# A change to a kernel

A Trainium2 kernel in raw Bass. Each change is traced through the code before it is run; then its result is given, and at the end why.

## The inputs

From the reference program:

~~~python
D_MODEL = 2048
BATCH = 1
SEQ = 256
DEPTH = 1
SSM_WIDTH = D_MODEL // 2
SSM_GROUP = 16
SSM_GROUPS = SSM_WIDTH // SSM_GROUP
SSM_STATE = 64
DT_MIN = 0.001
DT_MAX = 0.1
ATTN_HEADS = 8
HEAD_DIM = 128
ATTN_WIDTH = ATTN_HEADS * HEAD_DIM
MOBA_BLOCK = 256
MOBA_TOPK = 3
Q_BLOCK = 128
REL_BUCKETS = 32
REL_MAX_DIST = 128
D_FF = 4 * D_MODEL
N_MOD = 6
EPS = 1e-6
NEG_INF = -1e30
IN_WIDTH = SSM_WIDTH + 3 * ATTN_WIDTH + 2 * D_MODEL
D_RNN = 2048
N_RNN_BLOCKS = 8
RNN_BLOCK = D_RNN // N_RNN_BLOCKS
CONV_WIDTH = 4
LRU_C = 8.0
N_Q_HEADS = 32
N_KV_HEADS = 4
HEAD_DIM_2 = 64
Q_GROUP = N_Q_HEADS // N_KV_HEADS
WINDOW = 128
ATTN_BLOCK = 128
ROPE_THETA = 10000.0
D_FF_2 = 4 * D_MODEL
RMS_EPS = 1e-6
NEG_INF_2 = -1e30
IN_SPLITS = (D_RNN, D_RNN, N_Q_HEADS * HEAD_DIM_2, N_KV_HEADS * HEAD_DIM_2, N_KV_HEADS * HEAD_DIM_2, D_MODEL, D_MODEL)
IN_OFFSETS = tuple(int(o) for o in np.cumsum(IN_SPLITS)[:-1])
D_IN = int(sum(IN_SPLITS))
_drawn_inputs = setup_inputs
def setup_inputs(seed=0):
    out = dict(first_inputs(seed))
    for name, value in second_inputs(seed + 1).items():
        if name != "x":
            out[name + "_2"] = value
    return out
def setup_inputs(seed=0):
    import zlib
    import numpy as np
    out = dict(_drawn_inputs(seed))
    spreads = {}
    factors = {'rel_bias': 2.681,
     'norm_mix_g': 8.0,
     'ssm_a_re': 64.0,
     'ssm_a_im': 64.0,
     'ssm_log_dt': 64.0,
     'ssm_b_re': 64.0,
     'ssm_b_im': 64.0,
     'ssm_c_re': 64.0,
     'ssm_c_im': 64.0,
     'b_glu': 35.349,
     'norm_mlp_g': 5.078,
     'b_rg_a_2': 61.472,
     'b_rg_x_2': 8.0,
     'attn_sinks_2': 4.004,
     'conv_b_2': 3.519}
    for name, (base, spread) in spreads.items():
        noise = np.random.default_rng([zlib.crc32(name.encode()), seed]).standard_normal(out[name].shape)
        drawn = base * np.exp(spread * noise) if base else spread * noise
        out[name] = __import__('jax').numpy.asarray(drawn.astype(out[name].dtype))
    for name, factor in factors.items():
        out[name] = (out[name] * factor).astype(out[name].dtype)
    return out
~~~

## The kernel

This version passes the check below. Parts that the changes do not touch are left out, as marked.

~~~python
from contextlib import ExitStack
import math
import numpy as np
import concourse.bass as bass
from concourse import mybir
from concourse.alu_op_type import AluOpType as ALU
F32 = mybir.dt.float32
F32R = mybir.dt.float32r
I32 = mybir.dt.int32
ACT = mybir.ActivationFunctionType
AX = mybir.AxisListType.X
P = 128
T = 256
D = 2048
NEG = -1e30
RAWN = 4
SPN = 4
LOOK = 3
# ... lines 19 to 25 stand in the diff
NEARLY = NTAKEN + 3
TAKEN = {33: 0} | {36 + n * 27 // (NTAKEN - 1): n + 1 for n in range(NTAKEN - 1)}
EARLY = {31: (0,)} | {a - 3: (n,) for a, n in TAKEN.items() if n} | {61 + n: (NTAKEN + n,) for n in range(3)}
NWIDE = 56
NXN = 16
SSM0 = 24
MAGIC = 12582912.0
TWO_PI = 2.0 * math.pi
GELU_C = 0.7978845608028654
GELU_A = 0.044715
def two_pi_parts():
    c1 = np.float32(6.28125)
    c2 = np.float32(np.round((TWO_PI - float(c1)) * 2.0 ** 21) / 2.0 ** 21)
    c3 = np.float32(TWO_PI - float(c1) - float(c2))
    return float(c1), float(c2), float(c3)
C1, C2, C3 = two_pi_parts()
def bucket_of(n):
    if n < 16:
        return n
    v = np.log(np.float32(n) / np.float32(16)) / np.float32(math.log(128 / 16)) * np.float32(16)
    return min(16 + int(np.float32(v)), 31)
def constants():
    ident = np.eye(P, dtype=np.float32)
    hot = np.zeros((32, 384), np.float32)
    neg = np.zeros((8, 384), np.float32)
# ... lines 51 to 56 left out
    inv = np.float32(10000.0) ** (-np.arange(0, 64, 2, dtype=np.float32) / np.float32(64))
    part = np.zeros((P, 4), np.float32)
    par = (np.arange(P) // 16) % 2
    part[:, 1] = (par == 0)
    part[:, 2] = (par == 1)
    q, k = np.arange(P)[:, None], np.arange(P)[None, :]
    mask = np.concatenate([np.where(k > q, 0.0, NEG), np.where(k <= q, 0.0, NEG)], 1).astype(np.float32)
    return {"c_ident": ident, "c_hot": hot, "c_neg": neg, "c_part": part, "c_flip": ident[::-1], "c_mask": mask, "c_same": np.tile(np.eye(32, dtype=np.float32), (4, 4)),
            "c_freq": np.tile(inv.astype(np.float32), (P, 1))}
# ... lines 66 to 71 left out
class Points:
    def __init__(self, sem, *names):
        self.sem = sem
        self.value = {name: i + 1 for i, name in enumerate(names)}
# ... lines 76 to 89 left out
class Panel:
    def __init__(self, name, i, first, units, nk, operand, ready, freed, by_token=False):
        self.name, self.i, self.first, self.units, self.nk = name, i, first, units, nk
# ... lines 93 to 96 left out
        self.ids = list(range(first, first + units))
# ... lines 98 to 114 left out
def build(nc, I, out, scr_x, scr_b):
    with ExitStack() as ctx:
        program(nc, ctx, I, out, scr_x, scr_b)
def program(nc, ctx, I, out, scr_x, scr_b):
    def sb(name, shape, dt=F32):
        return ctx.enter_context(nc.sbuf_tensor(name, shape, dt))
    def sem(name):
        return ctx.enter_context(nc.semaphore(name))
# ... lines 123 to 139 left out
    aacc = sb("aacc", [P, 1024])
    PS = ctx.enter_context(nc.psum_tensor("PS", [P, 8, 512], F32))
    def fv(off, n):
        return F[:, off:off + n]
# ... lines 144 to 148 left out
    Q, K, V, BH, AW, GLT, XR, FFR = 10240, 12288, 14336, 16384, 18432, 20880, 10240, 0
    XC, Q2, KK, VN, ROT, GW, AWK2, GT, O = 0, 4096, 14336, 15360, 16384, 17408, 20480, 14336, 4096
    X2 = 21504
# ... lines 152 to 156 left out
    bnat, bsr = fv(X2, 2048), F[:, BB:BB + 1024].rearrange("p (q c t) -> p q c t", q=16, c=2)
    X3, u3, xr3, xc3, O3 = f3(XT, 16), f3(U, 8), f3(XR, 16), f3(XC, 16), f3(O, 16)
# ... lines 159 to 169 left out
    cact, A1, A2, hbg, spc, hba, hbx, eps = (dcol(i) for i in range(8))
# ... lines 171 to 174 left out
    st1, sd1, rt1 = (der[:, 14, o:o + 2] for o in (2, 4, 6))
    diag1 = fv(U, 256)
    sq4, sd4, rt4, sqw, diag4 = pw[:, 0, 6:8], pw[:, 0, 8:10], pw[:, 0, 10:12], pw[:, 1, 8:16], rstd[:, :]
    var4, bias4, rsf, sqs = pw[:, 0, 0:2], pw[:, 0, 2:4], pw[:, 0, 4:6], pw[:, 1, 0:8]
    mag, ec, es, fr, fi = (pv(i) for i in range(5))
    dt_, th_, a_, b_, c_, d_, g_ = (pv(i) for i in range(5, 12))
    ec2, es2, ar, ai, mag2, fr2, fi2 = dt_, th_, a_, b_, c_, d_, g_
    quad = lambda o, n=HALF: F[:, o:o + 4 * n].rearrange("p (e c n) -> p e c n", e=2, c=2)
    dmat = fv(SW, 256).rearrange("p (f m) -> p f m", f=8)
    zz_ = [quad(SW + 256), quad(SW + 768)]
    sv_ = [quad(SW + 1280, HALF + 1), quad(SW + 1796, HALF + 1)]
    sv_ += [RF[:, 12288 + 516 * i:12804 + 516 * i].rearrange("p (e c n) -> p e c n", e=2, c=2) for i in range(2)]
    ALONE = 6
    sv_of = lambda m: sv_[m % 2 if m < ALONE else m % 4]
    ptmp2 = quad(SW + 2560)
# ... lines 190 to 195 stand in the diff
    xh_ = [RF[:, 10240:11264], RF[:, 11264:12288], *ct2_]
    half_sum = lambda i: RF[:, 8192 + 1024 * i:9216 + 1024 * i] if i < 2 else RF[:, 10240 + 1024 * i:11264 + 1024 * i]
    pairs_bu = PS[:, 4:6, 0:T].rearrange("p e (c n) -> p e c n", c=2)
    ebase = (GB, E0)
    def etable(ft):
        o = ebase[ft // 4] + ft % 4 * 512
        return f3(o, 4, HALF), f3(o + 2048, 4, HALF)
    def e_at(ft):
        return e_done, ft // 4 + 1
    sqt, strip = fv(2048, 1024), lambda q: fv(2048 + (q % 6) * T, T)
    sumt = fv(3072, 256)
    ss2, r1 = fv(8960, 256), fv(8704, 256)
    awv = F[:, AW:AW + 3 * 772].rearrange("p (r n) -> p r n", r=3)
    SCALE1 = 128.0 ** -0.5
    aw2 = F[:, 17408:17408 + 2 * 1600].rearrange("p (r n) -> p r n", r=2)
    pos, nz, zz = (fv(ROT + i * 256, 256) for i in (1, 2, 3))
    cosb, sinb, whole = (fv(ROT + i * 64, 64) for i in range(3))
    pos_col, freq = fv(ROT + 192, 2), fv(8448, 32)
    RC, RT = 21504, 22528
    Ot, Xt = (F[:, o:o + 4096].rearrange("p (i n) -> p i n", i=2) for o in (O, 14336))
    Of = Ot
    gplb, og3 = fv(18432, 2048), fv(3072, 1024).rearrange("p (i n) -> p i n", i=2)
    msk, sink = fv(8192, 256), fv(8576, 32)
    gA, gM, gX, gY = fv(GW, 1024), fv(GW + 1024, 1024), fv(GW + 2048, 1024), fv(9216, 1024)
    g3 = lambda v, k=4: v.rearrange("p (k n) -> p k n", k=k)
    nb = lambda v, k=4: v.unsqueeze(1).broadcast_to([P, k, T])
    h, h_b, yg, ys, ya, mg, h2, hid = (Operand(R, *b) for b in ((0, 1), (1,), (2,), (0,), (3,), (1, 2), (0, 3), (1, 2)))
# ... lines 223 to 229 stand in the diff
    x_saved, bias_saved, out_saved = sem("x_saved"), sem("bias_saved"), sem("out_saved")
    v_own, a_own, g_own = sem("v_own"), sem("a_own"), sem("g_own")
    vt, at, gt_ = Tally(), Tally(), Tally()
    v_once = Points(sem("v_once"), "ones", "eps", "eps2", "cact", "ldt", "mag_arg", "angle", "turn", "turn2", "f", "f2",
                    "bias", "row0", "gfp", "rstd1", "ct2", "ga0", "ga1", "ga2", "A2", "rstd2", "angle2", "rope", "lam", "spc", "ss2", "rstd3", "r1", "y", "sum4", "rstd4",
                    "bias4", "biasf", "rstdf0", "rstdf1")
    a_once = Points(sem("a_once"), "th", "cols", "dt", "mag", "sin", "b", "std1", "part0", "part1", "part2", "part3", "part4", "std2", "sin2", "lam", "std3", "std3b",
                    "std4", "stdf0", "stdf1")
    p_once = Points(sem("p_once"), "c", "cols", "b", "bias", "stat1", "stat2", "stat3", "stat3b", "stat4b", "o_half")
    x_turned, x_copied, sq_done = sem("x_turned"), sem("x_copied"), sem("sq_done")
    c_masked, b_made, m_turned, m_copied = sem("c_masked"), sem("b_made"), sem("m_turned"), sem("m_copied")
    row_copied, row_turned, modrow, acc_turned, modacc = (sem(n) for n in (
        "row_copied", "row_turned", "modrow", "acc_turned", "modacc"))
    n1_scaled, n1_hi, h_ready = sem("n1_scaled"), sem("n1_hi"), sem("h_ready")
    evac_a = {n: sem("a_" + n) for n in ("ga", "gb", "q", "k", "v", "hid", "gr", "gt", "wo")}
    evac_v = {n: sem("v_" + n) for n in ("u", "ps", "pa", "res1", "ff", "res2", "hid", "conv", "rp", "ap", "o")}
    e_done = sem("e_done")
    bu_done, rot_done, scan_done, z_used, post_done, y_done = (sem(n) for n in (
        "bu_done", "rot_done", "scan_done", "z_used", "post_done", "y_done"))
    gelu_v, gelu_a, yg_ready = sem("gelu_v"), sem("gelu_a"), sem("yg_ready")
    bh_done, bh_copied, v_copied = sem("bh_done"), sem("bh_copied"), sem("v_copied")
    sc_done, max_done, exp_done, prob_done, pt_done, pt_copied, av_done, ya_hi, ya_ready = (sem(n) for n in (
        "sc_done", "max_done", "exp_done", "prob_done", "pt_done", "pt_copied", "av_done", "ya_hi", "ya_ready"))
# ... lines 253 to 304 left out
    for i in range(4):
        panel("pa", i, w2("w_proj_attn"), 0, 8, i * 512, ya, lambda k: (ya_ready, k + 1), (evac_v["pa"], i + 1), True)
# ... lines 307 to 344 left out
    assert len(unit_src) == NW
# ... lines 346 to 352 left out
    end_of = {(x.name, x.i): x.last for x in panels}
    ends = {x.last: x for x in panels}
    place = {id(x): n for n, x in enumerate(panels)}
    order = {id(x): n for n, x in enumerate(x for x in panels if x.name not in ("KV", "Q"))}
    for x in panels:
        if x.two_sums:
            x.bank = 4 * (x.i % 2)
        elif x.name in ("o", "conv") or x.name == "ff2" and x.i < 12:
            x.bank = 2 * (x.i % 4)
        elif x.name in ("KV", "Q"):
            x.bank = 4
        elif x.name == "ff2":
            x.bank = 2 * (x.i % 2)
        else:
            x.bank = 2 * (order[id(x)] % 2)
    def passed(name, i):
        return unit_done, end_of[name, i] + 1
    wada = w2("w_ada")
    units = []
    acc_groups = [(2, 0), (2, 1), (3, 0), (3, 1), (4, 0), (4, 1), (5, 0), (5, 1)]
    def ada_src(g, q, kt):
        return wada[kt * P:(kt + 1) * P, g * D + q * 1024:g * D + q * 1024 + 1024].rearrange("p (k n) -> p k n", k=1)
    def weight_unit(n):
        return "w", n, 4 if panel_of[n].nk == 4 else 2, unit_src[n]
    for a in range(NADA):
# ... lines 378 to 384 stand in the diff
            if x.units < 8 or x.name in ("glu", "ps", "pa"):
                return n, 7
# ... lines 387 to 405 stand in the diff
    for a in range(NADA):
        TICKS += [a - NADA] + ([TAKEN[a]] if a in TAKEN else [])
    TICKS += range(len(TAKEN), NW)
    def prepared(n):
        if n < 0:
            return [at_ada[n + NADA]] + [at_unit[i] for i in EARLY.get(n + NADA, ())]
        if n < len(TAKEN):
# ... lines 413 to 423 stand in the diff
        return PS[:, ((2, 3, 5) if k < 8 else (5, 6, 7))[k % 8 % 3], 0:T]
    pair = lambda i, a, b: {i: fv(a, 1024), i + 1: fv(b, 1024)}
    tables, outputs = pair(RAWN, E0, E0 + 1024), pair(RAWN + 2, CT, CT + 1024)
    more = ((0, NXN, tables, None), (NXN, NWIDE, {**tables, **outputs}, (x_copied, 8)), (NWIDE, NSTART, outputs, (x_copied, 8)),
            (at_unit[97], at_unit[440], pair(RAWN, V, V + 1024), (y_done, 16)))
    def time_of(j):
        return next((t for t in more if t[0] <= j < t[1]), None)
    place_of, latest = [], [-1] * STAGES
    for j in range(len(units)):
        t = time_of(j)
        i = min([*range(RAWN), *(t[2] if t else ())], key=lambda i: latest[i])
        place_of.append(i)
        latest[i] = j
    def slot(j):
        return place_of[j]
    users = [[j for j in range(len(units)) if slot(j) == i] for i in range(STAGES)]
    nth = {j: n for u in users for n, j in enumerate(u)}
    def words(j):
        i = slot(j)
        return raw[:, i, :] if i < RAWN else time_of(j)[2][i]
    def before(j):
# ... lines 445 to 453 stand in the diff
        for j, (kind, n, nk, src) in enumerate(units):
            if before(j) is not None:
                sp.wait_ge(*consumed(before(j)))
            if slot(j) >= RAWN and time_of(j)[3] and (before(j) is None or time_of(j) is not time_of(before(j))):
                sp.wait_ge(*time_of(j)[3])
            sp.dma_start(words(j).rearrange("p (k n) -> p k n", k=nk), src).then_inc(raw_in[slot(j)], 16)
        for i in range(2):
            for q in range(4):
                sp.wait_ge(f_out, 4 * i + q + 1)
                sp.dma_start(out[0, i * P:(i + 1) * P, q * 512:q * 512 + 512], Xt[:, i, q * 512:q * 512 + 512]).then_inc(out_saved, 16)
        sp.wait_ge(out_saved, 128)
        sp.wait_ge(x_saved, 16)
        sp.wait_ge(bias_saved, 16)
    X_TURN, COLUMNS, STD1, FACTOR1 = -NADA + 6, -NADA + 10, -NADA + 13, -NADA + 28
    B_TURN, MATRICES_C = -NADA + 11, len(TAKEN) + 2
# ... lines 469 to 471 left out
    def tensor_program():
# ... lines 473 to 479 left out
        def columns():
            pe.wait_ge(small_in, 16 * 18)
            pe.wait_ge(*v_once.at("ldt"))
            for i, (S, n) in enumerate(((S0, 128), (S1, 128), (S2, 112), (S3, 96))):
# ... lines 484 to 490 left out
        def x_turn():
            pe.wait_ge(x_in, 32)
            pe.wait_ge(*v_once.at("cact"))
            for f2 in range(8):
# ... lines 495 to 497 left out
                for i in range(2):
                    for j in range(2):
                        kt = 2 * f2 + j
                        t = pe.transpose(PS[:, bank, j * T + i * P:j * T + i * P + P], xn[:, i, kt * P:(kt + 1) * P], ident[:, :])
# ... lines 502 to 505 left out
        def stats(point, src, made, read, bank=4):
# ... lines 507 to 529 left out
        def row_matmuls(n, j):
            q, g, kt = n // 32, n % 2, n % 32 // 2
            pe.wait_ge(*landed(j))
            if n == 0:
                pe.wait_ge(*v_once.at("cact"))
            if n == 32:
                wait_bank(row_bank[1])
            for part in range(4):
                o = 32 * part
                t = pe.matmul(PS[o:o + 1, row_bank[q], g * T:g * T + T], cact[:, kt:kt + 1], words(j)[:, part * T:part * T + T],
                              start=(n % 32 == 0), stop=(kt == 15), skip_group_check=True)
            t.then_inc(row_done, 1)
        def row_close(q):
            bank = row_close_bank[q]
            pe.wait_ge(row_copied, q + 1)
            if q:
                wait_bank(bank)
            for g in range(2):
                for c in range(2):
                    o = 512 * q + T * g + P * c
                    t = pe.matmul(PS[:, bank, 8 * g + 4 * c:8 * g + 4 * c + 4], aacc[:, o:o + P], ident[:, 0:P:32],
                                  start=(g + c == 0), stop=True, skip_group_check=True)
            t.then_inc(row_turned, 1)
            if q:
                for bank in (4, 5, 6, 7):
                    free[bank] = (h_ready, 16)
# ... lines 556 to 562 stand in the diff
            t.then_inc(acc_turned, 1)
            free[bank] = (modacc, g + 1)
            yield
        def acc_fold(g, bank):
            yield
            yield
            pe.wait_ge(acc_folded, g)
            pe.wait_ge(bias_in, 16 * 10)
            wait_bank(bank)
            pe.matmul(PS[:, bank, 0:32], same, folded, start=True, stop=True).then_inc(acc_turned, 1)
            free[bank] = (modacc, g + 1)
            yield
        def b_turn():
            pe.wait_ge(bc_in, 32)
            wait_bank(5)
# ... lines 578 to 629 left out
        def ssm():
            pe.wait_ge(m_copied, 8)
            for i in range(18):
                r = i - 2
                if r >= 0:
# ... lines 635 to 642 left out
                    if r < ALONE:
                        outputs(ft, yb, [(j, sv_of(r)[:, j % 2]) for j in (j0, j0 + 1)]).then_inc(y_done, 1)
                    elif j0:
                        outputs(ft, yb, [(j, sv_of(r - 1 + j // 2)[:, j % 2]) for j in range(4)]).then_inc(y_done, 2)
# ... lines 647 to 685 left out
        def head(hd):
# ... lines 687 to 706 left out
            free[ba] = (ya_ready, hd + 1)
# ... lines 708 to 808 left out
        def main(n):
            if n < 0:
# ... lines 811 to 813 left out
                if units[j][0] == "row":
                    row_matmuls(units[j][1], j)
# ... lines 816 to 829 left out
            pe.wait_ge(lo_done, n + 1)
# ... lines 831 to 842 left out
            for c, k, m in todo:
# ... lines 844 to 847 left out
                end = u == x.units - 1 and (c, k, m) == [t for t in todo if t[2] == m][-1]
# ... lines 849 to 854 left out
            t.then_inc(unit_done, 1)
        def unit_of_two_sums(x, u, s, n):
            end = u == x.units - 1
            blocks = [(kk * 512 + m * P, 2 * u + kk, x.bank + m) for kk in range(2) for m in range(4)]
            pe.wait_ge(hi_done, n + 1)
            for c, k, bank in blocks:
                if bank == x.bank:
                    pe.wait_ge(*x.ready(k))
                pe.matmul(PS[:, bank, :].rearrange("p (h n) -> p h n", h=2), whi[:, s, c:c + P], x.operand.both(k),
                          start=(k == 0), stop=(k == 2 * x.units - 1), skip_group_check=True)
            pe.wait_ge(lo_done, n + 1)
            for c, k, bank in blocks:
                t = pe.matmul(PS[:, bank, 0:T], wlo[:, s, c:c + P], x.operand.hi(k), start=False,
                              stop=(k == 2 * x.units - 1), skip_group_check=True)
            t.then_inc(unit_done, 1)
        def unit_by_token(x, u, s):
            for kk in range(2):
# ... lines 872 to 874 left out
                for i in range(2):
                    o, first, end = PS[:, x.bank + i, :], k == 0, k == 2 * x.units - 1
# ... lines 877 to 880 left out
            t.then_inc(unit_done, 1)
        def by_half(x, u, s, i):
            for kk in range(2):
# ... lines 884 to 886 left out
                o, end = PS[:, x.bank + i, :], k == 2 * x.units - 1
# ... lines 888 to 892 left out
        def last_units(x, u, n):
# ... lines 894 to 897 left out
            for m in range(NW - SPN, NW):
                by_half(x, x.ids.index(m), m % SPN, 1).then_inc(unit_done, 1)
        def side(n):
# ... lines 901 to 919 left out
            for g, t in enumerate(close_tick):
                if n == t:
                    new.append((acc_fold if g else acc_close)(g, close_bank[g]))
            if n in ROW_CLOSE:
                new.append(row_close(ROW_CLOSE.index(n)))
            if n == end_of["k", 0] + 2:
# ... lines 926 to 928 left out
            if n == end_of["w_out", 3]:
                stats_by_tile("stat2", SQ_RES1 + 3, 0, a_once.at("std2"))
            new += [turn_f(q) for q in range(4) if n == end_of["ff2", 12 + q]]
            if n == end_of["ff2", 15] + 5 + F_LATER:
# ... lines 933 to 937 left out
            if n == end_of["wo2", 3]:
                new.append(turn_wo())
            if n == end_of["ff1", 19] + 2:
                new.append(stats4b())
            if n == end_of["ff1", 19] + 6:
                new.append(turn_x())
            return new
        woven(TICKS, main, side)
    HEAD_TICK = [end_of["v", i] + t for i in range(2) for t in ((2, 3, 4, 11), (2, 7, 11, 14))[i]]
    ROPED, TURN_LATER = [end_of["KV", 0]] + [end_of["Q", i] for i in range(4)], 3
    F_LATER = 3
    PAIR_TICK = [end_of["Q", 3] + 1 + 4 * (pr % 2) + 8 * (pr // 2) for pr in range(16)]
    SOFTPLUS_TICK = end_of["ff1", 4]
# ... lines 951 to 958 left out
    MERGE_TICK = [end_of["rp", 3] + t for t in (1, 2, 3, 5)]
    def vector_program():
        v = vec
        def setup():
# ... lines 963 to 971 left out
            v.scalar_tensor_tensor(cact, th_c, 1.0, PS[:, 6, 0:16], ALU.add, ALU.mult).then_inc(v_own, 1)
            v.wait_ge(v_own, vt.one())
            v.tensor_scalar(cact, cact, 0.5, None, ALU.mult).then_inc(v_once.sem, 1)
# ... lines 975 to 1117 left out
        def matrices_c():
            spread = F[:, CT:CT + 2048].rearrange("p (c f s n) -> p c f s n", c=2, f=8, s=2)
            v.wait_ge(row_done, 64)
# ... lines 1121 to 1179 left out
                t = v.tensor_scalar(diag1[:, i * P:i * P + P], ident[:, :], rt1[:, i:i + 1], None, ALU.mult)
            t.then_inc(v_once.sem, 1)
        def rows_added(q):
            yield
            v.wait_ge(row_turned, q + 1)
            for g in range(2):
                o = 16 * g + 8 * q
                by_part = lambda a: a.rearrange("p (r c) -> p r c", r=4)
                sums = PS[:, row_close_bank[q], 8 * g:8 * g + 8].rearrange("p (c r) -> p r c", c=2)
                t = v.tensor_tensor(by_part(mod[:, o:o + 8]), sums, by_part(cols[:, C_BADA + o:C_BADA + o + 8]), ALU.add)
            t.then_inc(modrow, 1)
        def modulation(g):
            o = acc_groups[g][0] * 16 + acc_groups[g][1] * 8
            yield
            v.wait_ge(acc_turned, g + 1)
# ... lines 1195 to 1202 stand in the diff
            v.tensor_reduce(folded, turned32.rearrange("p (b c) -> p b c", c=32), AX, ALU.add).then_inc(acc_folded, 1)
        def folded_added(g):
            o = acc_groups[g][0] * 16 + acc_groups[g][1] * 8
            bank = close_bank[g]
            yield
            yield
            yield
            v.wait_ge(acc_turned, g + 1)
            for q in range(4):
                rows_, sums = slice(32 * q, 32 * q + 32), PS[32 * q:32 * q + 32, bank, 0:32].rearrange("p (k b) -> p b k", b=4)
                t = v.tensor_tensor(mod[rows_, o:o + 8], sums[:, q, :], cols[rows_, C_BADA + o:C_BADA + o + 8], ALU.add)
            t.then_inc(modacc, 1)
        def ssm():
            for i in range(16):
                ft, j0 = i // 2, i % 2 * 2
# ... lines 1218 to 1244 left out
        def gelu(ft):
            yb = 6 + ft % 2
            x, g = ss[:, :], PS[:, yb, T:2 * T]
            v.wait_ge(y_done, 2 * ft + 2)
# ... lines 1249 to 1265 left out
        def head(hd):
# ... lines 1267 to 1291 left out
            v.tensor_tensor(ya.lo(hd), PS[:, ba, 0:256], ya.hi(hd).bitcast(F32), ALU.subtract).then_inc(ya_ready, 1)
# ... lines 1293 to 1345 left out
        def residual(x, gate, done, n0):
            full, p = banks(x), x.i % 4
            v.wait_ge(*passed(x.name, x.i))
            v.wait_ge(x2_in[p], 16)
# ... lines 1350 to 1497 left out
        def convolve(x):
# ... lines 1499 to 1511 left out
            for m in range(4):
# ... lines 1513 to 1516 left out
                for e in (1, 2, 3):
# ... lines 1518 to 1521 left out
                    elif m == 3:
# ... lines 1523 to 1716 left out
                add_squares(p, SQ_X)
        def token_factors():
            yield
            v.wait_ge(*p_once.at("stat4b"))
            v.tensor_scalar(var4, PS[:, 4, 0:2], 1.0 / D, 1e-6, ALU.mult, ALU.add).then_inc(v_own, 1)
            v.wait_ge(v_own, vt.one())
            v.scalar_tensor_tensor(bias4, var4, 1e-6, var4, ALU.mult, ALU.mult).then_inc(v_once.sem, 1)
        def partial_sum(idx, j):
            g, kt = idx // 16, idx % 16
            a = aacc[:, :]
            r = words(j)
            v.wait_ge(*landed(j))
            if kt == 0:
                if g == 0:
                    v.wait_ge(row_turned, 2)
# ... lines 1732 to 1738 stand in the diff
                v.scalar_tensor_tensor(a, r, cact[:, kt:kt + 1], a, ALU.mult, ALU.add).then_inc(acc_done, 1)
        def main(n):
            if n == -NADA:
                setup()
            for j in prepared(n):
                kind, i = units[j][0], units[j][1]
                if kind == "acc":
                    partial_sum(i, j)
                elif kind == "w":
                    v.wait_ge(hi_done, i + 1)
                    v.tensor_tensor(wlo[:, i % SPN, :], words(j), whi[:, i % SPN, :].bitcast(F32), ALU.subtract).then_inc(lo_done, 1)
        def side(n):
            new = []
            if n == -NADA + 6:
                widened()
# ... lines 1754 to 1764 left out
            for g, t in enumerate(close_tick):
                if n == t:
                    new.append(folded_added(g) if g else modulation(g))
            if n in fold_tick:
                folding(fold_tick[n])
# ... lines 1770 to 1780 left out
            if n == end_of["w_out", 3]:
                new.append(norm2())
            if n == end_of["w_out", 3] + 5:
# ... lines 1784 to 1790 left out
            if n == end_of["wo2", 3]:
                new.append(norm4())
            if n == end_of["ff1", 19] + 2:
# ... lines 1794 to 1828 left out
        woven(TICKS, main, side)
    def scalar_program():
        a = act
        def setup():
# ... lines 1833 to 1836 left out
            for i, name in enumerate(("ssm_b_re", "ssm_b_im")):
# ... lines 1838 to 1841 left out
            a.activation(th_c, PS[:, 6, 0:16], ACT.Tanh, scale=0.5).then_inc(a_once.sem, 1)
        def columns():
            a.wait_ge(*p_once.at("cols"))
            for i, n in enumerate((128, 128, 112, 96)):
# ... lines 1846 to 1853 left out
            a.activation(ec, th_, ACT.Sin, scale=0.5).then_inc(a_once.sem, 1)
# ... lines 1855 to 1868 left out
        def c_loads():
            for i, name in enumerate(("ssm_c_re", "ssm_c_im")):
# ... lines 1871 to 1877 left out
        def x_save():
            a.wait_ge(x_copied, 8)
            a.dma_start(scr_x, fv(XT, 4096)).then_inc(x_saved, 16)
        def deviation1():
            a.wait_ge(sq_done, 2)
            a.activation(sd1, st1, ACT.Sqrt, scale=1.0 / D, bias=eps[:, 0:1]).then_inc(a_once.sem, 1)
        def deviation():
            a.wait_ge(*p_once.at("stat2"))
            a.activation(rstd[:, :], PS[:, 4, 0:T], ACT.Sqrt, scale=1.0 / D, bias=eps[:, 0:1]).then_inc(a_once.sem, 1)
# ... lines 1887 to 1891 left out
        def row_copy(q):
            a.wait_ge(row_done, 32 * q + 32)
            a.copy(aacc[:, 512 * q:512 * q + 512], PS[:, row_bank[q], :]).then_inc(row_copied, 1)
# ... lines 1895 to 1922 left out
        def tanh_half(x, dst, done):
            a.wait_ge(*passed(x.name, x.i))
            a.activation(dst, banks(x), ACT.Tanh, scale=0.5).then_inc(done, 1)
        def gelu(ft):
# ... lines 1927 to 1929 left out
            a.activation(g, ss[:, :], ACT.Square, scale=math.sqrt(GELU_A)).then_inc(gelu_a, 1)
# ... lines 1931 to 1933 left out
            a.activation(g, g, ACT.Tanh, scale=GELU_C).then_inc(gelu_a, 1)
# ... lines 1935 to 1937 left out
            a.activation(yg.hi(ft), g, ACT.Copy, scale=0.5).then_inc(gelu_a, 1)
# ... lines 1939 to 1943 left out
        def values(x):
            a.wait_ge(*passed("v", x.i))
            a.copy(vn[:, :, x.i * 512:x.i * 512 + 512], PS[:, x.bank:x.bank + 2, :]).then_inc(evac_a["v"], 1)
        def head(hd):
# ... lines 1948 to 1961 left out
            a.activation(ya.hi(hd), PS[:, ba, 0:256], ACT.Copy).then_inc(ya_hi, 1)
        def glu(p, x):
            full = banks(x)
            a.wait_ge(*passed("glu", p))
            for m in range(4):
                k = 4 * p + m
                f = full[:, m * T:m * T + T]
                t = a.activation(f, f, ACT.Tanh, scale=0.5, bias=hbg[:, k:k + 1])
            t.then_inc(glu_t, 1)
            for half in range(2):
# ... lines 1972 to 1975 left out
                a.activation(ys.hi(4 * p + 2 * half, 2), full[:, half * 512:half * 512 + 512], ACT.Copy, scale=0.5).then_inc(glu_hi, 1)
            yield
        def gate_hi(x, op, n0):
# ... lines 1979 to 1981 left out
            a.activation(op.hi(4 * x.i, 4), turned_bank(x.i), ACT.Copy, scale=0.5).then_inc(mg_hi, 1)
# ... lines 1983 to 2007 left out
        def hidden(x, op, name2):
# ... lines 2009 to 2019 left out
            a.activation(op.hi(4 * (j % 4), 4), r, ACT.Copy).then_inc(hid_hi, 1)
        def rope_sines():
            a.wait_ge(*v_once.at("angle2"))
            a.activation(cosb, sinb, ACT.Sin, scale=0.5)
            a.activation(sinb, sinb, ACT.Sin).then_inc(a_once.sem, 1)
            warm_sqrt()
        def before_norm3(p):
# ... lines 2027 to 2029 left out
            squares(fv(XR + 1024 * p, 1024), SQ_RES2, p)
            yield
            yield
            for m in range(4):
                k = 4 * p + m
                a.activation(HU.hi(k), xr3[:, k, :], ACT.Copy, scale=gfp[:, k:k + 1]).then_inc(hu_hi, 1)
# ... lines 2036 to 2039 left out
            for m in range(4):
                k = 4 * p + m
                t = a.activation(sqt[:, m * T:m * T + T], xr3[:, k, :], ACT.Square, scale=gfc[:, k:k + 1])
# ... lines 2043 to 2048 left out
            a.activation(rstd[:, :], PS[:, 4, 0:T], ACT.Sqrt, scale=1.0 / D, bias=eps2).then_inc(a_once.sem, 1)
            a.wait_ge(*p_once.at("stat3b"))
            a.activation(r1, PS[:, 5, 0:T], ACT.Sqrt, scale=1.0 / D, bias=eps[:, 0:1]).then_inc(a_once.sem, 1)
            yield
            for n in range(10):
                if 0 < n < 9:
                    for q in (2 * n - 2, 2 * n - 1):
                        a.wait_ge(n3_scaled, q + 1)
                        a.activation(H.hi(q), strip(q), ACT.Copy).then_inc(n3_hi, 1)
                yield
        def convolve(x):
# ... lines 2060 to 2071 left out
            for m in range(4):
                k = 4 * p + m
                t = a.activation(xc3[:, k, :], full[:, m * T:m * T + T], ACT.Identity, scale=cols[:, C_CW + 48 + k:C_CW + 49 + k],
# ... lines 2075 to 2080 left out
            a.activation(xc.hi(4 * p, 4), fv(XC + 1024 * p, 1024), ACT.Copy).then_inc(xc_hi, 1)
        def gate_a(x):
# ... lines 2083 to 2086 left out
            for m in range(4):
                k = 4 * p + m
                t = a.activation(gA[:, m * T:m * T + T], full[:, m * T:m * T + T], ACT.Tanh, scale=0.5, bias=hba[:, k:k + 1])
# ... lines 2090 to 2092 left out
            a.activation(gM, gA, ACT.Tanh, scale=-1.0)
# ... lines 2094 to 2100 left out
        def gate_x(x):
# ... lines 2102 to 2104 left out
            for m in range(4):
                k = 4 * p + m
                t = a.activation(gX[:, m * T:m * T + T], full[:, m * T:m * T + T], ACT.Tanh, scale=0.5, bias=hbx[:, k:k + 1])
            t.then_inc(rx_a, 1)
        def gelu2(x):
# ... lines 2110 to 2118 left out
            a.activation(gY, gY, ACT.Tanh, scale=GELU_C).then_inc(yr_a, 1)
# ... lines 2120 to 2123 left out
            a.activation(xc.hi(4 * p, 4), gY, ACT.Copy).then_inc(yr_a, 1)
# ... lines 2125 to 2156 left out
        def merged(i):
            a.wait_ge(o2_copied, 4 * i + 4)
            a.wait_ge(*passed("rp", 3))
            a.activation(YA.hi(4 * i, 4), fv(Q2 + 1024 * i, 1024), ACT.Copy).then_inc(YA_hi, 1)
        def wo_evac(x):
# ... lines 2162 to 2166 left out
            if p == 3:
                a.wait_ge(*v_once.at("sum4"))
                a.activation(sd4, sq4, ACT.Sqrt, scale=1.0 / D, bias=eps[:, 0:1]).then_inc(a_once.sem, 1)
# ... lines 2170 to 2173 left out
        def norm4():
            for k in range(16):
                a.wait_ge(n4_v, k + 1)
                a.activation(H2.hi(k), xr3[:, k, :], ACT.Copy, scale=gmp[:, k:k + 1]).then_inc(n4_hi, 1)
# ... lines 2178 to 2180 left out
            for p in range(4):
                yield
                squares(fv(XR + 1024 * p, 1024), SQ_X, p)
# ... lines 2184 to 2190 left out
        def token_squares(x):
# ... lines 2192 to 2196 left out
            for i in range(2):
                if x.i == 15:
                    a.wait_ge(o_last, i + 1)
                a.activation(sqt[:, i * 512:i * 512 + 512], Ot[:, i, p * 512:p * 512 + 512], ACT.Square,
                             accum_out=sqs[:, 2 * p + i:2 * p + i + 1]).then_inc(f_sq, 1)
                if x.i == 15:
                    r = sqs[:, 6 + i:7 + i]
                    a.wait_ge(f_sq, 7 + i)
                    a.activation(r, r, ACT.Sqrt, scale=1.0 / D, bias=bias4[:, i:i + 1]).then_inc(a_once.sem, 1)
        def main(n):
            if n == -NADA:
                setup()
            for j in prepared(n):
                if units[j][0] == "w":
                    i = units[j][1]
                    a.wait_ge(*landed(j))
                    if i >= SPN:
                        a.wait_ge(unit_done, i - SPN + 1)
                    a.activation(whi[:, i % SPN, :], words(j), ACT.Copy).then_inc(hi_done, 1)
        def side(n):
            new = []
            if n == X_TURN:
                new.append(x_copies())
            if n == COLUMNS:
                columns()
            if n == B_TURN + 1:
                b_copy()
            if n == -NADA + 53:
                new.append(c_loads())
            if n == -34:
                bias_save()
            if n == NEARLY + 1:
                x_save()
            if n == SOFTPLUS_TICK:
                new.append(lambda_exp())
            if n == STD1:
                deviation1()
# ... lines 2234 to 2245 left out
            if n == end_of["k", 0] + 2:
                new.append(bias_tiles())
            new += [head(hd) for hd in range(8) if n == HEAD_TICK[hd]]
            if n in (end_of["w_out", 2], end_of["wo2", 2]):
                warm_sqrt()
            if n == end_of["w_out", 3]:
                new.append(norm2())
            if n == end_of["w_out", 3] + 8:
# ... lines 2254 to 2261 left out
            if n == end_of["wo2", 3]:
                new.append(norm4())
            if n == end_of["ff1", 19] + 6:
                new.append(turned_x())
            if n == end_of["o", 14] - 2:
# ... lines 2267 to 2274 left out
        def first_q(x):
            for e in range(5):
                yield
            a.wait_ge(y_done, 16)
            copied(x, fv(Q, 1024), evac_a["q"])
        def gate_a1(x):
# ... lines 2281 to 2284 left out
            a.activation(g, g, ACT.Tanh, scale=0.5).then_inc(evac_a["ga"], 1)
        def evacuation(x):
# ... lines 2287 to 2290 left out
            elif x.name == "ga" and i < 3:
                return [gate_a1(x)]
            elif x.name == "ga":
                a.wait_ge(x_saved, 16)
                tanh_half(x, fv(GA + 1024 * i, 1024), evac_a["ga"])
            elif x.name == "gb":
# ... lines 2297 to 2299 left out
            elif x.name in ("q", "k"):
# ... lines 2301 to 2303 left out
            elif x.name == "v":
                values(x)
            elif x.name == "glu":
                return [glu(i, x)]
            elif x.name == "pa":
                return [gate_hi(x, mg, 0)]
            elif x.name == "w_out":
                if i < 3:
                    a.wait_ge(evac_v["res1"], i + 1)
                    squares(fv(XR + 1024 * i, 1024), SQ_RES1, i)
                else:
                    a.wait_ge(n_sum, SQ_RES1 + 3)
                    last_squares(fv(XR + 3072, 1024), [(last_res, 1), (last_res, 2), (last_res, 3), (evac_v["res1"], 4)])
            elif x.name == "ff1":
                return [hidden(x, hid if i < 16 else HID, "ff2" if i < 16 else "o")]
            elif x.name == "ff2" and i > 11:
                return [before_norm3(i - 12)]
            elif x.name == "conv":
                return [convolve(x)]
            elif x.name == "rg_a":
                return [gate_a(x)]
            elif x.name == "rg_x":
                gate_x(x)
            elif x.name == "yr":
                return [gelu2(x)]
            elif x.name == "KV":
                values2(x)
            elif x.name == "gr":
# ... lines 2332 to 2334 left out
            elif x.name == "gt":
# ... lines 2336 to 2338 left out
            elif x.name == "ap":
                return [gate_hi(x, MG, 4)]
            elif x.name == "wo2":
                wo_evac(x)
            elif x.name == "o" and i > 11:
                return [once(token_squares, x)]
            return []
        woven(TICKS, main, side)
    def pool_program():
# ... lines 2348 to 2414 left out
        def ssm():
# ... lines 2416 to 2418 left out
            for i in range(17):
                m = i - 1
                if m >= 0:
# ... lines 2422 to 2430 left out
                    elif m > ALONE + 3:
                        g.wait_ge(y_done, m // 2 * 2 - 2)
                    elif m > ALONE + 1:
                        g.wait_ge(y_done, m - 3)
                    elif 1 < m < ALONE:
                        g.wait_ge(y_done, m - 1)
                    g.tensor_tensor(s_, z_, ccb, ALU.mult)
                    wait_scratch()
                    g.tensor_tensor(ptmp2, z_, snb, ALU.mult).then_inc(z_used, 1)
                    g.wait_ge(z_used, m + 1)
                    g.tensor_tensor(s_[:, :, 0, :], s_[:, :, 0, :], ptmp2[:, :, 1, :], ALU.subtract)
                    g.tensor_tensor(s_[:, :, 1, :], s_[:, :, 1, :], ptmp2[:, :, 0, :], ALU.add).then_inc(post_done, 1)
                    scratch["read"] = post_done, m + 1
                for p in range(4):
                    yield from ssm_pause(4 * i + p)
        def bias_loads():
            g.wait_ge(y_done, 16)
            g.wait_ge(bias_saved, 16)
            g.dma_start(same, I["c_same"]).then_inc(bias_in, 16)
            g.dma_start(fv(AW + 2320, P), I["c_flip"]).then_inc(bias_in, 16)
# ... lines 2451 to 2462 stand in the diff
                g.dma_start(dst, src).then_inc(rope_in, 16)
        def last_weight():
            g.wait_ge(evac_a["wo"], 4)
            g.dma_start(gplb, I["norm_mlp_post_2"][0:1, :].broadcast_to([P, D])).then_inc(gpl_in, 16)
        def scaled_o(x):
            p = x.i % 4
            c = slice(p * 512, p * 512 + 512)
            g.wait_ge(gpl_in, 16)
# ... lines 2471 to 2478 stand in the diff
                small_loads()
                new.append(e_tables())
            if n == SSM0:
# ... lines 2482 to 2489 stand in the diff
                last_weight()
            new += [scaled_o(x) for x in panels[-4:-1] if n == x.last]
            return new
        woven(TICKS, main, side)
    sync_program()
    tensor_program()
    vector_program()
    scalar_program()
    pool_program()
_OUT = (1, 256, 2048)
def kernel(**inputs):
    import concourse.bacc as bacc
    from concourse.bass_utils import run_bass_kernel_spmd
    nc = bacc.Bacc("TRN2", target_bir_lowering=False, num_devices=1, dynamic_dma_scratch_size=4096)
    arrays, aps = {}, {}
    for name, a in list(inputs.items()) + list(constants().items()):
        a = np.ascontiguousarray(a)
        arrays["in_" + name] = a
        aps[name] = nc.dram_tensor("in_" + name, a.shape, mybir.dt.from_np(a.dtype), kind="ExternalInput").ap()
    out = nc.dram_tensor("out_0", _OUT, F32, kind="ExternalOutput").ap()
    scr_x = nc.dram_tensor("scr_x", (P, 4096), F32, kind="Internal").ap()
    scr_b = nc.dram_tensor("scr_b", (8, 384), F32, kind="Internal").ap()
    build(nc, aps, out, scr_x, scr_b)
    r = run_bass_kernel_spmd(nc, [arrays], core_ids=[0])
    return r.results[0]["out_0"]
~~~

## The check

Each version is built for the chip and then run in the instruction-level simulator with its race detector on. The run must end, and the outputs must be finite and agree with the reference within bounds. A version can fail by a data race, a semaphore race, a deadlock, NaN or inf, wrong values, a read of memory that it has not written, or a refusal by the build. The simulator fills memory that was never written with NaN and refuses most reads of bytes that still belong to an earlier tile.

## Change 1, to the kernel above

~~~diff
--- before.py
+++ after.py
@@ -19,7 +19,9 @@
 NW = 984
 NADA = 64
 STAGES = 8
-ADAP = ((20, 0), (78, 16), (84, 21), (101, 29), (185, 96), (207, 96), (300, 128))
+ADAP = ((20, 0), (78, 16), (84, 17), (174, 48), (207, 48), (300, 80))
+ADAP_POOL = ((92, 0), (116, 16), (150, 32), (182, 48))
+ACC_ON = ("v", "g", "v", "g", "v", "g", "v", "v")
 LAG = 2
 HALF = 128
 NTAKEN = 17
@@ -190,6 +192,7 @@
     ptmp16 = fv(16384, 1024).rearrange("p (k n) -> p k n", k=16)
     u_even, u_odd = (u3.rearrange("p f (c e) -> p f e c", e=2)[:, :, e, :] for e in range(2))
     turned32, folded, same = fv(X2, 1024), fv(X2 + 1024, 32), fv(X2 + 1056, P)
+    aacc2 = fv(X2 + 2048, 1024)
     lb2 = fv(X2, 2048).rearrange("p (c f s) -> p c f s", c=2, f=8)
     ct2_ = [fv(X2 + 2048, 1024), RF[:, 15360:16384]]
     ct2 = [x.rearrange("p (f s) -> p f s", f=8) for x in ct2_]
@@ -223,7 +226,7 @@
     HU, H, xc, YA, MG, H2, HID = (Operand(R, *b) for b in ((0, 3), (1, 2), (0, 3), (0, 3), (1, 2), (0, 3), (1, 2)))
     raw_in = [sem(f"raw_in{i}") for i in range(STAGES)]
     hi_done, lo_done, unit_done = sem("hi_done"), sem("lo_done"), sem("unit_done")
-    acc_done, row_done, acc_folded = sem("acc_done"), sem("row_done"), sem("acc_folded")
+    acc_done, pacc_done, row_done, acc_folded = sem("acc_done"), sem("pacc_done"), sem("row_done"), sem("acc_folded")
     c_in, small_in, x_in, hot_in, bc_in, bias_in, rope_in = (sem(n) for n in (
         "c_in", "small_in", "x_in", "hot_in", "bc_in", "bias_in", "rope_in"))
     x2_in = [sem(f"x2_in{p}") for p in range(4)]
@@ -378,7 +381,10 @@
         units.append(("row", a, 1, ada_src(a % 2, a // 32, a % 32 // 2)))
         units += [weight_unit(n) for n in EARLY.get(a, ())]
     NSTART = len(units)
-    extra = [("acc", 16 * n + kt, 1, ada_src(g, q, kt)) for n, (g, q) in enumerate(acc_groups) for kt in range(16)]
+    ordinal = [ACC_ON[:n].count(on) for n, on in enumerate(ACC_ON)]
+    extra = {on: [(kind, 16 * ordinal[n] + kt, 1, ada_src(*acc_groups[n], kt)) for n in range(8) if ACC_ON[n] == on for kt in range(16)]
+             for on, kind in (("v", "acc"), ("g", "pacc"))}
+    schedule = {"v": (ADAP, len(extra["v"])), "g": (ADAP_POOL, len(extra["g"]))}
     def close_at(n):
         while True:
             x = panel_of[n]
@@ -387,19 +393,19 @@
             if 2 <= x.ids.index(n) < 5 and (x.name != "ff1" or x.i > 1):
                 return n, panels[place[id(x)] + 1].bank
             n += 1
-    xs_, ys_ = zip(*ADAP)
-    resume, closes = 0, []
+    resume = 0
     for n in range(NEARLY, NW):
         units.append(weight_unit(n))
-        late = int(np.interp(n, xs_, ys_)) - 128 + len(extra)
-        for e in range(min(1 if late < 4 else 2, late) if n >= resume else 0):
-            units.append(extra.pop(0))
-            if len(extra) % 16 == 0:
-                closes.append(close_at(n - LOOK + 1 + LAG))
-                if len(closes) == 1:
-                    resume = closes[0][0] + LOOK + 1
-                break
-    assert not extra
+        for on, left in extra.items():
+            points, total = schedule[on]
+            late = int(np.interp(n, *zip(*points))) - total + len(left)
+            for e in range(min(1 if late < 4 else 2, late) if n >= resume or on == "g" else 0):
+                units.append(left.pop(0))
+                if len(left) % 16 == 0:
+                    if on == "v" and not resume:
+                        resume = close_at(n - LOOK + 1 + LAG)[0] + LOOK + 1
+                    break
+    assert not any(extra.values())
     at_unit = {u[1]: j for j, u in enumerate(units) if u[0] == "w"}
     at_ada = [j for j, u in enumerate(units[:NSTART]) if u[0] != "w"]
     TICKS = []
@@ -413,11 +419,14 @@
             return []
         first = max(NSTART, at_unit[min(n - 1 + LOOK, NW - 1)] + 1)
         return range(first, at_unit[min(n + LOOK, NW - 1)] + 1)
-    acc_tick = {units[j][1]: n for n in TICKS for j in prepared(n) if units[j][0] == "acc"}
-    close_tick = [n for n, bank in closes]
-    fold_tick = {acc_tick[16 * g + 15]: g for g in range(1, 8)}
-    assert all(acc_tick[16 * g + 15] < close_tick[g] for g in range(8))
-    close_bank = [bank for n, bank in closes]
+    acc_tick = {units[j][:2]: n for n in TICKS for j in prepared(n) if units[j][0] in ("acc", "pacc")}
+    last_of = [("acc" if on == "v" else "pacc", 16 * ordinal[n] + 15) for n, on in enumerate(ACC_ON)]
+    fold_at = [acc_tick[u] + (0 if u[0] == "acc" else 3) for u in last_of]
+    fold_tick = {t: g for g, t in enumerate(fold_at) if g}
+    closes = [close_at(t + LAG) for t in fold_at]
+    close_tick, close_bank = [n for n, bank in closes], [bank for n, bank in closes]
+    assert len(fold_tick) == 7 and all(fold_at[g] < close_tick[g] for g in range(8))
+    assert all(close_tick[g] + 2 < fold_at[g + 1] for g in range(7))
     row_bank, row_close_bank = (0, 7), (2, 5)
     rstd1 = PS[:, 4, T:2 * T]
     def norm_tile(k):
@@ -445,9 +454,13 @@
         return users[slot(j)][nth[j] - 1] if nth[j] else None
     def consumed(j):
         kind, n = units[j][0], units[j][1]
-        return {"w": lo_done, "acc": acc_done, "row": row_done}[kind], n + 1
+        return {"w": lo_done, "acc": acc_done, "pacc": pacc_done, "row": row_done}[kind], n + 1
+    def summed(g):
+        return {"acc": acc_done, "pacc": pacc_done}[last_of[g][0]], last_of[g][1] + 1
     def landed(j):
         return raw_in[slot(j)], 16 * (nth[j] + 1)
+    def freed_by(on, i):
+        return acc_folded, [g for g in range(8) if ACC_ON[g] == on][i - 1]
     def modacc_at(g, q):
         return modacc, acc_groups.index((g, q)) + 1
     def sync_program():
@@ -556,7 +569,7 @@
             yield
         def acc_close(g, bank):
             a = aacc[:, :]
-            pe.wait_ge(acc_done, 16 * g + 16)
+            pe.wait_ge(*summed(g))
             wait_bank(bank)
             for j in range(8):
                 t = pe.matmul(PS[:, bank, j:j + 1], a[:, j * P:j * P + P], ones[:, 0:1], start=True, stop=True)
@@ -1195,8 +1208,8 @@
             v.tensor_tensor(mod[:, o:o + 8], PS[:, close_bank[g], 0:8], cols[:, C_BADA + o:C_BADA + o + 8], ALU.add).then_inc(modacc, 1)
         def folding(g):
             v.wait_ge(y_done, 16)
-            v.wait_ge(acc_done, 16 * g + 16)
-            v.transpose(turned32, aacc[:, :]).then_inc(v_own, 1)
+            v.wait_ge(*summed(g))
+            v.transpose(turned32, aacc[:, :] if ACC_ON[g] == "v" else aacc2).then_inc(v_own, 1)
             v.wait_ge(v_own, vt.one())
             if g > 1:
                 v.wait_ge(acc_turned, g)
@@ -1732,7 +1745,7 @@
                 elif g == 1:
                     v.wait_ge(acc_turned, 1)
                 else:
-                    v.wait_ge(acc_folded, g - 1)
+                    v.wait_ge(*freed_by("v", g))
                 v.tensor_scalar(a, r, cact[:, 0:1], None, ALU.mult).then_inc(acc_done, 1)
             else:
                 v.wait_ge(acc_done, idx)
@@ -2451,12 +2464,11 @@
             for hd in range(8):
                 src = bass.AP(tensor=scr_b.tensor, offset=scr_b.offset + hd * 384, ap=[[1, P], [1, T]])
                 g.dma_start(fv(AW + hd * T, T), src).then_inc(bias_in, 16)
-        def second_loads():
+        def second_load(p, heads, n):
             g.wait_ge(x_saved, 16)
-            for p, heads, n in ((0, 4, 138), (2, 4, 146), (1, 8, 156), (3, 8, 166)):
-                g.wait_ge(ya_ready, heads)
-                g.wait_ge(unit_done, n)
-                g.dma_start(fv(XR + 1024 * p, 1024), scr_x[:, 1024 * p:1024 * p + 1024]).then_inc(x2_in[p], 16)
+            g.wait_ge(ya_ready, heads)
+            g.wait_ge(unit_done, n)
+            g.dma_start(fv(XR + 1024 * p, 1024), scr_x[:, 1024 * p:1024 * p + 1024]).then_inc(x2_in[p], 16)
         def rope_loads():
             for dst, src in ((pos.bitcast(I32), I["positions_2"][0:1, :].broadcast_to([P, T])), (msk, I["c_mask"]),
                              (freq, I["c_freq"]), (sink, I["attn_sinks_2"][0:1, :].broadcast_to([P, 32]))):
@@ -2471,8 +2483,22 @@
             g.wait_ge(f_sq, 2 * p + 2)
             g.tensor_tensor(Ot[:, :, c], Ot[:, :, c], gplb[:, c].unsqueeze(1).broadcast_to([P, 2, 512]), ALU.mult).then_inc(f_scaled, 1)
             yield
+        def partial_sum(idx, j):
+            i, kt = idx // 16, idx % 16
+            r = words(j)
+            g.wait_ge(*landed(j))
+            if kt == 0:
+                g.wait_ge(y_done, 16)
+                if i:
+                    g.wait_ge(*freed_by("g", i))
+                g.tensor_scalar(aacc2, r, cact[:, 0:1], None, ALU.mult).then_inc(pacc_done, 1)
+            else:
+                g.wait_ge(pacc_done, idx)
+                g.scalar_tensor_tensor(aacc2, r, cact[:, kt:kt + 1], aacc2, ALU.mult, ALU.add).then_inc(pacc_done, 1)
         def main(n):
-            return
+            for j in prepared(n):
+                if units[j][0] == "pacc":
+                    partial_sum(units[j][1], j)
         def side(n):
             new = []
             if n == -NADA:
@@ -2482,8 +2508,9 @@
                 new.append(ssm())
             if n == end_of["q", 0] + 2:
                 bias_loads()
-            if n == end_of["v", 1]:
-                second_loads()
+            for p, heads, t in ((0, 4, 138), (2, 4, 146), (1, 8, 156), (3, 8, 166)):
+                if n == t:
+                    second_load(p, heads, t)
             if n == end_of["w_out", 3]:
                 rope_loads()
             if n == end_of["wo2", 3]:
~~~

### Trace

1. Hunks in order.
- Schedules: `ADAP` is rewritten, and `ADAP_POOL` and `ACC_ON` are added. Groups 1, 3, 5 go to Pool ("g") and 0, 2, 4, 6, 7 to Vector ("v").
- `aacc2 = fv(X2 + 2048, 1024)`, which is F[23552:24576].
- Semaphore `pacc_done`.
- `extra` becomes two lists: 80 "acc" units and 48 "pacc" units. Their interleaving with the weights changes, and so do the staging slots.
- `fold_at`, `closes`, `close_tick`, `close_bank` and the asserts are recomputed.
- `consumed`, `summed`, `freed_by`.
- `acc_close` and `folding` wait on `summed(g)`; `folding` picks its source; Vector's `partial_sum` waits on `freed_by("v", g)`.
- `second_loads` becomes four calls at ticks 138, 146, 156, 166.
- Pool gets `partial_sum` and a real `main`.

2. Does each group get its own units? `ordinal` for groups 0..7 is 0,0,1,1,2,2,3,4. Vector indices reach 16*4+15 = 79, Pool's 16*2+15 = 47. The ends of `ADAP` (80) and `ADAP_POOL` (48) equal those totals, so `late` drains both lists before 984 and `assert not any(extra.values())` holds. The source is `ada_src(*acc_groups[n], kt)`, the right pair for each group.

3. Panel positions are needed. A unit is 1024 words, so K=2048 with 512 columns is 8 units. The widths give u and ga 0-47, gb 48-79, and q, k and v together 80-127 on the natural order. Glu, ps and pa follow (8+16+16), then w_out from about 168. The panel list itself is left out; `bias_loads` at `end_of["q", 0] + 2` and the unit counts 138..166 fit this.

4. Do the asserts hold? An extra after weight w is consumed at tick w-2.
- Group 0: 16 at n=78, tick 76, close_at(78), about 82.
- Group 1: Pool 16 at n=116, tick 114, fold 117, close_at(119) = 122. 82+2 < 117.
- Group 2: 32 at 84+15*90/31 = 127.5, so n=128, fold 126. 122+2 = 124 < 126. Close is 128 with bank 7 if a short panel starts there.
- Group 3: n=150, tick 148, fold 151. Close is about 153.
- Group 4: n=174, fold 172; close is about 178.
- Group 5: n=182, tick 180, fold 183. 178+2 = 180 < 183. Close is about 186.
- Group 6: 64 at n=254, fold 252. Group 7: n=300, fold 298.
The folds are seven distinct ticks in rising order. The tightest gaps are two and three ticks, and they hold on this panel order.

5. Are the accumulators freed correctly? `freed_by("g", i)` uses [1,3,5][i-1]: i=1 waits acc_folded 1 and i=2 waits 3, exactly the folding that read the previous Pool sum. `freed_by("v", g)` uses [0,2,4,6,7][g-1]: g=2 waits 2, g=3 waits 4, g=4 waits 6. For g=1 the old `acc_turned, 1` covers PE's read of group 0. Each folding increments once, in order 1..7, so no value is reached early. Vector waiting on its own folding is satisfied because that fold is emitted in the tick of the last partial, and `break` keeps the next group's first unit out of that tick.

6. Read-after-write on Pool: first trip idx 0 waits landed and y_done 16 and makes pacc_done 1. idx 1 waits pacc_done 1. A middle trip, idx 24 (i=1, kt=8), waits 24. The last, idx 47, waits 47 and makes 48. `summed(5)` = (pacc_done, 48), `summed(1)` = 16, `summed(3)` = 32. Vector's transpose of aacc2 waits on exactly those. `cact` is written before any PE output counted by y_done, as PE waits on `v_once.at("cact")` earlier. Its first read on Pool is ordered through that chain.

7. Who else holds F[23552:24576]? `ct2_[0]` is the same range, and `xh_` contains it. These are SSM buffers whose product is read by PE before y_done 16, and Pool waits `g.wait_ge(y_done, 16)`. The uses of `xh_` are in left-out lines. `turned32`, `folded` and `same` end at X2+1184. `RC`/`RT` end at 23552, exactly the new start. `bnat` also ends there, and the AW views end below 21504. V staging slots are 14336..16384. No printed overlap remains, and since `ct2_[0]` already covers the range, F reaches it.

8. Could Pool's y_done wait precede its own SSM instructions? Pool's first pacc follows weight 94 (24/16 per unit from 92), so its tick is 92. The `ssm_pause` body is left out. `bias_loads` is emitted by a plain call at tick 89 and also waits y_done 16. The passing kernel therefore already has all Pool SSM work emitted by then, or it would hang. Tick 92 is later.

9. Does the held staging slot starve a weight that y_done needs? From NSTART to at_unit[97] only four slots exist. The units are w94, pacc0, w95, pacc1, w96, acc, w97. The three after pacc0 take the other slots; the acc after w96 would reuse pacc0's and so needs y_done 16. Before the change, w97 takes slot 4, and sync waits `(y_done, 16)` from `more` before it. Weights through 96 load before y_done either way. Vector consumes that acc in tick 94, directly before w97, so nothing useful is cut off. No cycle.

10. Slot release: `consumed` returns (pacc_done, n+1) for "pacc", and sync waits on it before reloading. `landed` uses one semaphore per slot, so two transfers in flight do not share one.

11. Second loads in the Pool stream. At tick 138, Pool waits ya_ready 4 and unit_done 138, meaning unit 137. Pool has already consumed extras through weight 140, so weight 137 is not behind an unconsumed pacc. The same holds at 146, 156 and 166. For ya_ready 8 at tick 156, head 7 starts at about 127+14 = 141. Even a few ticks' overrun leaves six slots plus LOOK. The data waits before each DMA are unchanged, so XR is still safe to overwrite.

12. Could Vector and Pool wait on each other? Folding 3 at tick 151 needs Pool through tick 148, which follows the 146 load needing unit_done 146. Vector prepared unit 145 at tick 142. Folding 5 at 183 needs Pool past the 166 load, prepared at 162. Both run forward.

13. PSUM: `close_bank` values pass through `wait_bank` and `free[bank] = (modacc, g + 1)`. Closes stay at least two ticks before the next fold, so `folded` is protected by acc_turned. Pool touches no PSUM: words, cact and aacc2 are SBUF.

14. Operand legality: Pool `tensor_scalar` and `scalar_tensor_tensor` on fp32 SBUF with a [P,1] scalar. The Trainium skill names GpSimd elementwise work as slower, and does not say that this form is barred or explicitly supported. The same partitions are used throughout, so no cross-core read arises.

15. Weighing: no fault is found. The riskiest new access is Pool's write of aacc2 over `ct2_[0]`, closed by `g.wait_ge(y_done, 16)` and, for later groups, `freed_by("g", i)`. Remaining doubt is the unseen users of `xh_`, the Pool instruction form, and the panel order behind the asserts. The forecast is a pass.

Verdict before the run: it passes the check (chance of passing: 80 in 100).

### Result

The version was refused by the build.

~~~text
ValueError: I-31127: Engine Pool is invalid for TensorScalarPtr instruction. Must be DVE. A scalar_tensor_tensor runs only on the Vector engine (DVE), and the compiler refuses the program. Use nc.vector.scalar_tensor_tensor
  line 2520, in pool_program: woven(TICKS, main, side)
  line 111, in woven: main(n)
  line 2501, in main: partial_sum(units[j][1], j)
  line 2497, in partial_sum: g.scalar_tensor_tensor(aacc2, r, cact[:, kt:kt + 1], aacc2, ALU.mult, ALU.add).then_inc(pacc_done, 1)
~~~

## Trying a fix

The build refuses `g.scalar_tensor_tensor(aacc2, r, cact[:, kt:kt + 1], aacc2, ALU.mult, ALU.add)`, because that form runs only on the Vector engine. Change 1 set it off by copying Vector's accumulation into Pool's new `partial_sum`. At idx 0, kt is 0 and `g.tensor_scalar` was accepted; idx 1 is the first to reach the refused line. A repair can split the step into a multiply and an add on Pool, with the product stored in between and a completion wait separating them. The staged words `r` can hold it: the slot belongs to this unit until the add raises `pacc_done`, so no new buffer is needed. A semaphore `pacc_scaled` counts the multiplies, idx - i through unit idx. No other printed Pool line uses the refused form.

~~~diff
--- before.py
+++ after.py
@@ -228,4 +228,5 @@
     hi_done, lo_done, unit_done = sem("hi_done"), sem("lo_done"), sem("unit_done")
     acc_done, pacc_done, row_done, acc_folded = sem("acc_done"), sem("pacc_done"), sem("row_done"), sem("acc_folded")
+    pacc_scaled = sem("pacc_scaled")
     c_in, small_in, x_in, hot_in, bc_in, bias_in, rope_in = (sem(n) for n in (
         "c_in", "small_in", "x_in", "hot_in", "bc_in", "bias_in", "rope_in"))
@@ -2494,6 +2495,8 @@
                 g.tensor_scalar(aacc2, r, cact[:, 0:1], None, ALU.mult).then_inc(pacc_done, 1)
             else:
+                g.tensor_scalar(r, r, cact[:, kt:kt + 1], None, ALU.mult).then_inc(pacc_scaled, 1)
+                g.wait_ge(pacc_scaled, idx - i)
                 g.wait_ge(pacc_done, idx)
-                g.scalar_tensor_tensor(aacc2, r, cact[:, kt:kt + 1], aacc2, ALU.mult, ALU.add).then_inc(pacc_done, 1)
+                g.tensor_tensor(aacc2, aacc2, r, ALU.add).then_inc(pacc_done, 1)
         def main(n):
             for j in prepared(n):
~~~

Both replacement forms are already accepted on Pool in this kernel. The multiply follows `landed(j)`; the add waits for the product and the previous sum, and `pacc_done` still rises once per unit, so slot release and the foldings keep their counts. The product is written where only the next load, held by `consumed`, writes. One more semaphore could exceed a limit, and the build stop may hide a race on `aacc2` with left-out users of `xh_` or a scheduling fault. A pass is likelier. Chance of passing: 77 in 100.

The patched version passed the check.

The run confirms that the build accepts both Pool instructions and that the race detector, values and bounds hold in the simulator; the patched version was not run on a chip. The patch cures the fault: the refused form is gone, groups 1, 3 and 5 stay on Pool, and the new wait orders only a real dependence. It gives up the fused step, so each unit after the first of a sum takes two Pool instructions.

## Why change 1 failed

The rule comes from the builder's message: `scalar_tensor_tensor` belongs to the Vector engine alone, so the engine that issues it decides the case, and no order of events matters. Before the change the form appeared in the printed accumulation only in Vector's `partial_sum`, and Pool's `main` was a bare `return`, which kept it off Pool. The passing run bears this out: the same scaled sum builds once it is a multiply and an add.

On a chip. The build refuses this version, so no program exists and nothing reaches a chip.

The trace in hindsight. Step 14 went wrong. It named `scalar_tensor_tensor` on Pool, reported neither a bar nor explicit support, and moved on; step 15 then listed "the Pool instruction form" only as a leftover doubt behind a pass. Finding no rule against the form was taken as legality.

The printed code gave a warning. Every printed compute instruction of the passing Pool program is `g.tensor_tensor`, while `scalar_tensor_tensor` appears only as `v.scalar_tensor_tensor`. The change moves that very form to Pool, a new pairing of engine and instruction. That does not prove a refusal: `g.tensor_scalar` was just as new there, and it was accepted. It did make the form a larger risk than the `aacc2` write that step 15 chose, and with the form replaced that write passed the race detector.

Step 4 is sound in its arithmetic: from (84, 17) to (174, 48) the slope is 31/90, so 32 falls at 84+15*90/31 = 127.5, as written. Its closing banks and ticks rest on an assumed panel order, as the trace itself says. The build got past the asserts and into Pool's `main`, so they held.

To carry over. When a change moves work from the Vector engine to Pool, check each instruction form for that engine; a fused `scalar_tensor_tensor` is accepted only on Vector, according to the builder's message.
